# A change to a kernel

A Trainium2 kernel in Tile. Each change is traced through the code before it is run; then its result is given, and at the end why.

## The inputs

From the reference program:

~~~python
D_MODEL = 2048
BATCH = 1
SEQ = 256
DEPTH = 1
HEAD_DIM = 128
ATTN_GROUPS = ((128, 1), (512, 4), (2048, 16))
N_GROUPS = 3
ATTN_HEADS_PER_GROUP = 8
ATTN_QKV_WIDTH = N_GROUPS * ATTN_HEADS_PER_GROUP * HEAD_DIM
ATTN_OUT_WIDTH = ATTN_HEADS_PER_GROUP * HEAD_DIM
HGRN_HEADS = 8
HGRN_KEY_DIM = 128
HGRN_VAL_DIM = 128
HGRN_WIDTH = HGRN_HEADS * HGRN_KEY_DIM
HGRN_CHUNK = 64
ROPE_THETA = 10000.0
NORM_EPS = 1e-6
D_FF = -(-8 * D_MODEL // (3 * 256)) * 256
IN_COLS = 3 * ATTN_QKV_WIDTH + 4 * HGRN_WIDTH + 2 * D_MODEL
kernel_name = "hybrid_dilated_attn_hgrn2_gated_block"
_drawn_inputs = setup_inputs
def setup_inputs(seed: int = 0) -> dict:
    key = jax.random.key(seed)
    ks = jax.random.split(key, 16)
    f32 = jnp.float32
    def w(k, shape, fan_in):
        return jax.random.normal(k, shape, f32) * (fan_in ** -0.5)
    def gain(k, shape):
        return 1.0 + 0.02 * jax.random.normal(k, shape, f32)
    return {
        "x": jax.random.normal(ks[0], (BATCH, SEQ, D_MODEL), f32),
        "w_in": w(ks[1], (DEPTH, D_MODEL, IN_COLS), D_MODEL),
        "w_attn_branch": w(ks[2], (DEPTH, ATTN_OUT_WIDTH, D_MODEL), ATTN_OUT_WIDTH),
        "w_hgrn_branch": w(ks[3], (DEPTH, HGRN_HEADS * HGRN_VAL_DIM, D_MODEL), HGRN_HEADS * HGRN_VAL_DIM),
        "w_mix_out": w(ks[4], (DEPTH, D_MODEL, D_MODEL), D_MODEL),
        "hgrn_lower_bounds": 0.1 * jax.random.normal(ks[5], (DEPTH + 1, HGRN_WIDTH), f32),
        "hgrn_norm_gain": gain(ks[6], (DEPTH, HGRN_HEADS * HGRN_VAL_DIM)),
        "norm_mix_pre": gain(ks[7], (DEPTH, D_MODEL)),
        "norm_mix_post": gain(ks[8], (DEPTH, D_MODEL)),
        "w_ffn_gate_up": w(ks[9], (DEPTH, D_MODEL, 2 * D_FF), D_MODEL),
        "w_ffn_down": w(ks[10], (DEPTH, D_FF, D_MODEL), D_FF),
        "norm_ffn_pre": gain(ks[11], (DEPTH, D_MODEL)),
        "norm_ffn_post": gain(ks[12], (DEPTH, D_MODEL)),
    }
def setup_inputs(seed=0):
    import zlib
    import numpy as np
    out = dict(_drawn_inputs(seed))
    spreads = {}
    factors = {'hgrn_lower_bounds': 5.505,
     'hgrn_norm_gain': 3.56,
     'norm_mix_post': 3.467,
     'norm_ffn_pre': 3.494,
     'norm_ffn_post': 5.042}
    for name, (base, spread) in spreads.items():
        noise = np.random.default_rng([zlib.crc32(name.encode()), seed]).standard_normal(out[name].shape)
        drawn = base * np.exp(spread * noise) if base else spread * noise
        out[name] = __import__('jax').numpy.asarray(drawn.astype(out[name].dtype))
    for name, factor in factors.items():
        out[name] = (out[name] * factor).astype(out[name].dtype)
    return out
~~~

## The kernel

This version passes the check below. Parts that the changes do not touch are left out, as marked.

~~~python
from collections import deque
from contextlib import ExitStack
from itertools import product
import numpy as np
import concourse.bacc as bacc
import concourse.bass as bass
import concourse.tile as tile
from concourse import mybir
from concourse._compat import with_exitstack
from concourse.bass_utils import run_bass_kernel_spmd
from concourse.masks import make_identity
F32 = mybir.dt.float32
# ... lines 13 to 17 left out
P = 128
S = 256
D = 2048
KD = D // P
# ... lines 22 to 28 left out
COL_Q, COL_K, COL_V = 0, 3072, 6144
COL_QR, COL_FR, COL_IR, COL_GR = 9216, 10240, 11264, 12288
COL_GA, COL_GB = 13312, 15360
H7 = (0, 1, 2)
PLAIN = [(m, 0) for m in range(KD // 2)]
GATE_UP = [(3, 0), (4, 0), (0, 1), (5, 0), (1, 1), (6, 0), (2, 1), (7, 0)]
FOUR = [(4, 0), (0, 1), (5, 0), (1, 1), (6, 0), (2, 1), (3, 1), (7, 0)]
MIX = [
    [(2, 0), (3, 0), (4, 0), (0, 1), (5, 0), (6, 0), (1, 1), (7, 0)],
    [(2, 0), (3, 0), (0, 1), (4, 0), (1, 1), (5, 0), (6, 0), (7, 0)],
]
GATE_UP3 = [(3, 0), (4, 0), (0, 2), (5, 0), (1, 1), (6, 0), (2, 2), (7, 0)]
# ... lines 41 to 48 stand in the diff
        self.xs, self.evac = xs, evac
        self.pre, self.mid, self.post = pre, mid, post
        self.per = 4 if kind == "W" else 2
        self.width = 1024 // self.per
        self.steps = nk // self.per
        self.banks = None
class Wide:
    def __init__(self, w, cols, order, xs, seven, evac, flip, prep=None, pre=None, mid=None,
                 turn=None, halves=False):
        self.w, self.cols, self.order, self.xs, self.seven = w, cols, order, xs, seven
        self.evac, self.flip, self.prep, self.pre, self.mid = evac, flip, prep, pre, mid
        self.turn, self.halves, self.post = turn, halves, None
        self.last7 = max((i for i, (m, s) in enumerate(order) if s), default=None)
        self.bank, self.open, self.rest = {}, set(), None
# ... lines 63 to 71 left out
def tile_hybrid_block(ctx: ExitStack, tc: tile.TileContext, t, out):
    nc = tc.nc
    PSUM = bass.MemoryType.PSUM
    cpool = ctx.enter_context(tc.tile_pool(name="cpool", bufs=1, reuse_waits="tile"))
    stream = ctx.enter_context(tc.tile_pool(name="stream", bufs=1, reuse_waits="tile"))
    rpool = ctx.enter_context(tc.tile_pool(name="rpool", bufs=1, reuse_waits="tile"))
    hpool = ctx.enter_context(tc.tile_pool(name="hpool", bufs=1, reuse_waits="tile"))
    accp = ctx.enter_context(tc.tile_pool(name="accp", bufs=4, space=PSUM))
    auxp = ctx.enter_context(tc.tile_pool(name="auxp", bufs=4, space=PSUM))
    ctx.enter_context(tc.manual_schedule())
    serial = [0]
    def nm(s):
        serial[0] += 1
        return f"{s}_{serial[0]}"
    def rslot(s):
        return rpool.tile([P, 1024], F32R, tag="r", bufs=16, name=nm(s))
    def hslot(s):
        return hpool.tile([P, 2, 512], F32, tag="h", bufs=4, name=nm(s))
# ... lines 90 to 93 left out
    def p3(s, dtype, n, bufs, tag=None):
        return wide_pool[-1].tile([P, n], dtype, tag=tag or s, bufs=bufs, name=nm(s))
    def small(s, n=8, bufs=6):
        return cpool.tile([P, n], F32, tag=f"small{n}", bufs=bufs, name=nm(s))
    def mm(ps, lhsT, rhs, start, stop):
        nc.tensor.matmul(ps, lhsT, rhs, start=start, stop=stop, skip_group_check=True)
# ... lines 100 to 103 left out
        nc.scalar.activation(y, ss, AF.Ln, scale=1.0 / n, bias=bias[0])
        nc.scalar.activation(y, y, AF.Exp, scale=-0.5)
# ... lines 106 to 131 left out
    colg = cpool.tile([P, 48], F32, name="colg")
    r1c = cpool.tile([P, 2], F32, name="r1c")
# ... lines 134 to 138 left out
    dram = ctx.enter_context(
        tc.tile_pool(name="dram", bufs=1, space=bass.MemoryType.DRAM, reuse_waits="tile")
    )
    ph1 = ExitStack()
    kp = ph1.enter_context(tc.tile_pool(name="kp", bufs=1, reuse_waits="tile"))
    amask = kp.tile([P, 2, 512], F32, name="amask")
# ... lines 145 to 148 left out
    ph0 = ExitStack()
    wide_pool = [ph0.enter_context(tc.tile_pool(name="p0", bufs=1, reuse_waits="tile"))]
    cs = wide_pool[0].tile([P, 2, S], F32, name="cs")
    gainr = []
    fp = []
# ... lines 154 to 160 stand in the diff
        ph0.close()
        wide_pool.pop()
        fp.append(ph1.enter_context(tc.tile_pool(name="fp", bufs=1, reuse_waits="tile")))
        attnT.append(Split("attnT", 8))
        recT.append(Split("recT", 8))
    blocks, chunks, wides, steps = [], [], [], []
    items_pre = {}
    items, slots, loaded = [], [], [0]
    def add(*args, **kw):
        b = Block(*args, **kw)
        blocks.append(b)
        for c in range(b.steps):
            j = len(chunks)
            if c % 2 == 0:
# ... lines 175 to 191 stand in the diff
        wides.append(b)
        for i in range(len(b.order)):
            n = len(steps)
            slots.append(lambda n=n: load_wide(n))
            items.append((steps, n, len(slots) - 1))
            steps.append([b, i, None, None])
# ... lines 198 to 201 left out
    def raw_slot():
        return stream.tile([P, 2048], F32, tag="raw", bufs=N_RAW, name=nm("raw"))
    def load_pair(j):
        raw = raw_slot()
        for i in range(2):
            b, c = chunks[j + i][:2]
            dst = chunks[j + i][2] = raw[:, i * 1024 : (i + 1) * 1024]
            rows = b.per * P
            src = b.w[c * rows : (c + 1) * rows, b.col : b.col + b.width]
            nc.sync.dma_start(
                dst.rearrange("p (k c) -> p k c", k=b.per),
                src.rearrange("(k p) c -> p k c", p=P),
            )
    def load_wide(n, pieces=None):
        b, i = steps[n][:2]
        m, by7 = b.order[i]
        if steps[n][2] is None:
            steps[n][2] = raw_slot()
        raw = steps[n][2]
        if by7 == 2:
            pieces = ((0, (1,)), (1, (0, 1)))
            nc.sync.dma_start(raw[:, :512], pre[n][:, :512])
        for g, ks in pieces or ((0, (0, 1)), (1, (0, 1))):
            at = g * 1024 + ks[0] * 512
            src = b.w[
# ... lines 227 to 232 left out
    pre, pre_in = {}, {}
    def weight_sums(jobs):
        def pieces(n):
            b, i = steps[n][:2]
            m = b.order[i][0]
            return [
                b.w[(2 * m + k) * P : (2 * m + k + 1) * P, b.cols[g] : b.cols[g] + 512]
                for g, k in product(range(2), repeat=2)
            ]
        def copy(n, lo):
            if lo == 0:
                pre[n] = dram.tile([P, 2048], F32, name=nm("presum"))
            r = pieces(n)
            for at, q in ((1, 0), (2, 0), (0, 1), (3, 3))[lo : lo + 2]:
                nc.gpsimd.dma_start(pre[n][:, at * 512 : (at + 1) * 512], r[q])
        def add(n, to, src):
            nc.gpsimd.dma_start(pre[n][:, to * 512 : (to + 1) * 512], src, accum_op=OP.add)
        stages = (
            (lambda n: copy(n, 0), lambda n: copy(n, 2)),
            (lambda n: add(n, 1, pieces(n)[1]), lambda n: add(n, 2, pieces(n)[2])),
            (lambda n: add(n, 0, pre[n][:, 1024:1536]),),
            (lambda n: add(n, 3, pre[n][:, :512]),),
        )
        for at in range(len(jobs) + 3):
            for lag in (3, 2, 1, 0):
                for part in stages[lag]:
                    if 0 <= at - lag < len(jobs):
                        part(jobs[at - lag])
                    yield
            yield
            yield
    def weight_sums_beside(jobs, slot):
        for n in jobs:
            x = [slot("pre") for _ in range(2)]
            b, i = steps[n][:2]
            m = b.order[i][0]
            r = [x[g][:, c * 512 : (c + 1) * 512] for g, c in ((0, 1), (0, 0), (1, 0), (1, 1))]
            for q, (g, k) in enumerate(product(range(2), repeat=2)):
                rows = slice((2 * m + k) * P, (2 * m + k + 1) * P)
                nc.gpsimd.dma_start(r[q], b.w[rows, b.cols[g] : b.cols[g] + 512])
            for _ in range(4):
                yield
            for at, (to, by) in enumerate(((2, 0), (0, 1), (1, 2), (3, 1))):
                nc.vector.tensor_add(r[to], r[to], r[by])
                if at % 2:
                    yield
            pre[n] = dram.tile([P, 2048], F32, name=nm("presum"))
            for g in range(2):
                nc.gpsimd.dma_start(pre[n][:, g * 1024 : (g + 1) * 1024], x[g])
            for _ in range(3):
                yield
# ... lines 284 to 289 left out
    def ahead_of_time(i):
        kind, n = items[i][:2]
# ... lines 292 to 298 left out
    def split(i):
        if i < len(items):
            kind, n = items[i][:2]
            (split_wide if kind is steps else split_chunk)(n)
# ... lines 303 to 307 left out
    def multiply(i):
        kind, n = items[i][:2]
# ... lines 310 to 336 left out
    def multiply_chunk(j, sides=(0, 1)):
        b, c = chunks[j][:2]
        wh, wl = (w.rearrange("p (k c) -> p k c", k=b.per) for w in chunks[j][3:])
        if b.banks is None:
            b.banks = [acc_bank() for _ in range(2)]
        for s in sides:
            if s == 1 and c == 0 and b.mid:
                b.mid()
            for kk in range(b.per):
                k = b.per * c + kk
                first, last = k == 0, k == b.nk - 1
                xh, xl, both = b.xs(k)
# ... lines 349 to 356 left out
                pair = [(b.banks[s], h, both), (b.banks[s][:, :S], l, xh)]
                for i, (ps, x, y) in enumerate(pair if k % 2 == 0 else pair[::-1]):
                    mm(ps, x, y, first and i == 0, last and i == 1)
    def split_wide(n):
# ... lines 361 to 399 left out
        steps[n][3] = hi, lo, high, low
    def below(s):
        return p3(s, F32R, 1536, 4, "d")
    def sum_slot():
        return p3("sum", F32, 1536, 3 if fp else 1)
    def multiply_wide(n, sides=(0, 1), groups=(0, 1), between=lambda: None):
        b, i = steps[n][:2]
        m, by7 = b.order[i]
        def bank(key, side):
            if key not in b.bank:
                b.bank[key] = acc_bank() if b.flip != (side == 1) else aux()
            return b.bank[key]
        def prod(key, x, w, j, last=False):
            ps = bank(key, 0 if type(key) is tuple else 1)
            wh, wl = (v[:, j * 512 : (j + 1) * 512] for v in w)
            mm(ps, x[0], wh, key not in b.open, False)
            mm(ps, x[0], wl, False, False)
            mm(ps, x[1], wh, False, last)
            b.open.add(key)
        def act_of(s, k):
            return [x[:, s * P : (s + 1) * P] for x in b.xs(2 * m + k)[:2]]
        w = steps[n][3]
        if not by7:
            if n == 0:
                for g, k, s in product(range(2), repeat=3):
                    prod((s, g), act_of(s, k), w, 2 * g + k)
                between()
                return
            for s in sides:
                for g in groups:
                    for k in range(2):
                        prod((s, g), act_of(s, k), w, 2 * g + k, i == len(b.order) - 1 and k == 1)
                if s == 0:
# ... lines 433 to 436 left out
        prod((0, 1), act_of(0, 1), t, 3)
        prod("p1", act_of(0, 0), t, 2, last)
        prod((0, 0), sums(3), t, 1)
        prod("p6", sums(1), t, 0, last)
        between()
        prod("p5", sums(0), d, 1, last)
        prod("p7", sums(2), d, 0, last)
        prod((1, 1), act_of(1, 1), d, 2)
    def gather_first(b):
# ... lines 446 to 448 left out
        e, x = b.rest, b.bank
# ... lines 450 to 452 left out
    def gather_second():
# ... lines 454 to 457 left out
        e, x = b.rest, b.bank
# ... lines 459 to 462 left out
    def complete(b, key):
        add_to = nc.vector.tensor_add if key[1] else nc.vector.tensor_sub
        add_to(b.rest[key], b.bank[key], b.rest[key])
# ... lines 466 to 481 left out
    def pair_sums(src, out, slot, pairs=H7):
# ... lines 483 to 495 left out
    class Split:
        def __init__(self, s, nk, slot=rslot):
# ... lines 498 to 500 left out
        def __call__(self, k):
            x = self.slots[k // 2]
            both = self.flat[k // 2][:, k % 2 * 512 : k % 2 * 512 + 512]
# ... lines 504 to 532 left out
    def transpose_in(src, gcol, dst, c, apart=False):
        ps = []
        for k in (2 * c, 2 * c + 1):
            if apart or not ps:
                bank = aux()
            ps.append(bank[:, :S] if apart else bank[:, (k % 2) * S : (k % 2 + 1) * S])
            for b in range(2):
                nc.tensor.transpose(
                    ps[-1][:, b * P : (b + 1) * P],
                    src[k // 4][:, b, (k % 4) * P : (k % 4 + 1) * P],
                    ident,
                )
        def high(kk):
            k = 2 * c + kk
            nc.scalar.activation(dst(k)[0], ps[kk], AF.Copy, scale=gcol[:, k : k + 1])
        def low(kk):
            k = 2 * c + kk
            nc.vector.scalar_tensor_tensor(
                out=dst(k)[1], in0=ps[kk], scalar=gcol[:, k : k + 1],
                in1=dst.f32(k), op0=OP.mult, op1=OP.subtract,
            )
        if apart:
            return high, low
        high(0), high(1), low(0), low(1)
# ... lines 557 to 570 left out
    evacs, turns, lanes, queue = deque(), deque(), [deque(), deque()], deque()
    back, beside, turned, hold, gathers = deque(), [deque() for _ in BESIDE], deque(), [False], []
# ... lines 573 to 580 left out
    def flush(q):
        while q:
            advance(q)
# ... lines 584 to 590 left out
    def flush_lanes():
        while queue or any(lanes):
            advance_lanes()
    xt = [hslot("x") for _ in range(4)]
    xv = t["x"][0].rearrange("(b p) c -> p b c", p=P)
    xT = Split("xT", KD)
# ... lines 597 to 623 left out
        for _ in range(24):
# ... lines 625 to 630 left out
    def bounds():
        for _ in range(2):
# ... lines 633 to 636 left out
        nc.vector.tensor_copy(colg[:, 16:48], ps[:, 16:48])
        l0, l1 = colg[:, 32:40], colg[:, 40:48]
# ... lines 639 to 649 left out
        nc.vector.tensor_scalar(lb1, lb, -1.0, 1.0, op0=OP.mult, op1=OP.add)
        ready.add("lb")
    def keep_warm(n):
        ps = aux()
        for _ in range(n):
            mm(ps, warm[:, :P], warm, True, True)
    def start():
        keep_warm(WARM)
        ps = aux()
        nc.tensor.transpose(ps[:, :16], rowg[:16], ident[:16, :16])
        nc.vector.tensor_copy(colg[:, :16], ps[:, :16])
        high, low = transpose_in(xt, colg, xT, 0, True)
        for kk in range(2):
            high(kk)
            low(kk)
            split_first(0, kk)
        keep_warm(BRIDGE)
        transpose_in(xt, colg, xT, 1)
        split_first(0, 2)
        split_first(0, 3)
        lanes[0].append(opening())
        lanes[1].append(bounds())
    def more_x(c):
        if 0 < c < KD // 2 - 1:
            transpose_in(xt, colg, xT, c + 1)
        if c == 2:
            lanes[1].append(pair_sums(xT, x7, lambda: rslot("so"), range(4)))
    fT, staysT, movesT, gN, iN = {}, {}, {}, {}, {}
    def turned_inputs():
        planes = {}
        for half, name in product(range(2), "fq"):
            planes[name, half] = rslot("planes").bitcast(U16)
            for z in range(2):
                c = slice(z * 512, (z + 1) * 512)
                nc.sync.dma_start_transpose(
                    planes[name, half][:, z * 1024 : (z + 1) * 1024].rearrange("p (n t) -> p n t", n=4),
                    waits[name, half][:, c],
# ... lines 687 to 693 left out
        def join(copy, half, z, to, c, plane):
            copy(
                to.bitcast(U16).rearrange("p (h t z) -> p z h t", h=4, z=2)[:, z],
                plane[:, z * 1024 : (z + 1) * 1024]
                .rearrange("p (h c t) -> p c h t", h=4, c=2)[:, c],
            )
        while not fp:
            yield
        for half in range(2):
            f, stays, moves = fT[half], staysT[half], movesT[half] = [fslot(n) for n in ("f", "st", "mv")]
            for z in range(2):
                for c in range(2):
                    join(nc.scalar.copy, half, z, f[:, c * 512 : (c + 1) * 512], c, planes["f", half])
                for c, to in enumerate((stays, moves)):
                    join(nc.vector.tensor_copy, half, z, to[:, 512:], c, planes["q", half])
                yield
            by_head = f.rearrange("p (c h t) -> p h c t", c=2, h=4)
            for h in range(4):
                g = 4 * half + h
                nc.vector.tensor_scalar(
                    by_head[:, h], by_head[:, h], lb1[:, g : g + 1], lb[:, g : g + 1],
                    op0=OP.mult, op1=OP.add,
                )
            lanes[0].append(recurrence(half))
            for _ in range(11):
                yield
        nc.sync.dma_start(amask, t["amask"])
    def totals(b, then):
        while "r1c" not in ready:
            yield
        keys = ((0, 0), (0, 1), (1, 0), (1, 1))
        if b.rest:
            for key in keys:
                complete(b, key)
            yield
        for key in keys:
            then(key, b.rest[key] if b.rest else b.bank[key])
# ... lines 731 to 733 left out
    def stored(names, func):
        def ev(b):
            def then(key, src):
                s, g = key
                e = b.rest[key]
                nc.scalar.activation(e, src, func, scale=r1c[:, s : s + 1])
                if names[g] not in waits:
                    waits[names[g]] = dram.tile([S, 512], F32, name=nm("waits"))
                nc.scalar.dma_start(waits[names[g]][s * P : (s + 1) * P, :], e)
            return totals(b, then)
        return ev
    def planes_stored(names, func, then_table=None):
        def ev(b):
            while "r1c" not in ready:
                yield
            for key in ((0, 0), (0, 1), (1, 0), (1, 1)):
                complete(b, key)
            for s, g in product(range(2), repeat=2):
                yield
                e, flat = b.rest[s, g], (ptile("flat") if s else amask[:, g, :]).bitcast(U16)
                nc.scalar.activation(e, e, func, scale=r1c[:, s : s + 1])
                nc.scalar.activation(
                    flat.rearrange("p (z c) -> p z c", z=2),
                    e.bitcast(U16).rearrange("p (c z) -> p z c", z=2), AF.Copy,
                )
                if names[g] not in waits:
                    waits[names[g]] = dram.tile([S, 1024], U16, name=nm("waits"))
                nc.scalar.dma_start(waits[names[g]][s * P : (s + 1) * P, :], flat)
            yield
            if then_table:
                nc.scalar.preload_act_table_set(then_table)
        return ev
    def evac_i(b):
        def then(key, src):
            s, g = key
            if s == 0:
                iN[g] = hslot("v")
            nc.scalar.activation(iN[g][:, s, :], src, AF.Copy, scale=r1c[:, s : s + 1])
        return totals(b, then)
    def evac_g(b):
        def then(key, src):
            s, g = key
            if s == 0:
                gN[g] = hslot("g")
            d = gN[g][:, s, :]
            nc.scalar.activation(d, src, AF.Silu, scale=r1c[:, s : s + 1])
            nc.vector.tensor_mul(d, d, gainr[0][:, g * 512 : (g + 1) * 512])
        return totals(b, then)
    def nslot(s):
        return fslot(s).rearrange("p (b c) -> p b c", b=2)
    def fetch(dst, key, rows, **sizes):
        nc.sync.dma_start(dst, waits[key].rearrange(rows, **sizes))
    def fetch_values(half):
        for g in range(3):
            vN[half, g] = nslot("v")
            fetch(vN[half, g], ("v", g, half), "(j two) c -> j two c", two=2)
    def fetch_gate(key, slot):
        def go():
            gates[key] = slot("gate")
# ... lines 793 to 804 stand in the diff
                nc.scalar.activation(w[o : o + 64], src[n : n + 64], AF.Copy)
            yield
            u = src
            nc.vector.tensor_mul(u, src, by_rows(cos, 2))
            nc.vector.tensor_mul(w, w, by_rows(sin, 2))
# ... lines 810 to 832 stand in the diff
                        mm(ps[:, P * (g + 1) : P * (g + 2)], q[:, h, own], k[:, h, own], True, True)
            yield
            ps, ms = [], []
            for par in range(2):
                p, m = ptile("p"), small("m")
                nc.vector.tensor_tensor_reduce(
                    out=p, in0=scores[par], in1=amask[:, par, :], scale=1.0, scalar=3e38,
                    op0=OP.add, op1=OP.min, accum_out=m[:, 0:1],
                )
                nc.scalar.activation(p, p, AF.Exp, scale=-1.0, bias=m[:, 0:1], accum_out=m[:, 1:2])
# ... lines 843 to 850 left out
            banks = [aux(), aux()]
            for c, (par, p) in product(range(4), enumerate(ps)):
                at = c % 2 * S + par * P
                nc.tensor.transpose(
                    banks[c // 2][:, at : at + P], p[:, c * P : (c + 1) * P], ident
                )
            yield
            for p, bank in zip(ps, banks):
                nc.scalar.activation(p, bank, AF.Copy)
            yield
            o = aux()
            for c in range(2):
                mm(o[:, :S], vN[half, 0][:, c, hs], ps[0][:, c * S : (c + 1) * S], c == 0, False)
            for c, par in product(range(2, 4), range(2)):
# ... lines 865 to 875 stand in the diff
        ov = o[:, :S].rearrange("p (two j) -> p two j", two=2)
        def high():
            nc.scalar.activation(hi.rearrange("p (j two) -> p two j", two=2), ov, AF.Copy)
        def low():
            nc.vector.tensor_sub(
                lo.rearrange("p (j two) -> p two j", two=2), ov,
                attnT[0].f32(k).rearrange("p (j two) -> p two j", two=2),
            )
        return [high, low]
    def recurrence(half):
        f, stays, moves, g = fT[half], staysT[half], movesT[half], gN[half]
        keys = moves[:, :512], stays[:, :512]
        queries = stays[:, 512:], moves[:, 512:]
        def strided(x, at, *dims):
            x = x[:, :]
            return bass.AP(
                tensor=x.tensor, offset=x.offset + at, ap=[list(x.ap[0])] + [list(d) for d in dims]
# ... lines 893 to 897 left out
        at, ends = (fslot(n) for n in ("at", "end"))
        hl = fp[0].tile([P, 1024], F32R, tag="f", bufs=N_F, name=nm("hl"))
        hl = [(hl[:, :512], hl[:, 512:])]
        nc.gpsimd.memset(at, 0.0)
        hold[0] = True
        if half == 0:
            nc.vector.tensor_copy(onesr, ones)
        for c in range(2):
            nc.vector.tensor_scalar(keys[c], chunk(f, c), -1.0, 1.0, op0=OP.mult, op1=OP.add)
        used, end = 0, f
        def high(c, n):
            nc.scalar.activation(hl[c][0], ends[:, n * 512 : (n + 1) * 512], AF.Copy)
        def low(c, n):
            nc.vector.tensor_sub(
                hl[c][1], ends[:, n * 512 : (n + 1) * 512], hl[c][0].bitcast(F32)
            )
        def added(c):
            ps = aux()
            for n in range(2):
                mm(ps, onesr, hl[c][n], n == 0, n == 1)
# ... lines 918 to 922 left out
                ps.rearrange("p (e t) -> p e t", e=4),
            )
        yield
        for c in range(2):
# ... lines 927 to 933 stand in the diff
        for c in range(2):
            nc.vector.tensor_mul(queries[c], queries[c], chunk(f, c))
        low(1, 1)
        yield
# ... lines 938 to 952 left out
        for lev, w in enumerate((*LEVELS, 64)):
# ... lines 954 to 957 left out
            for h in range(4) if w > 1 else ():
                mm(
# ... lines 960 to 968 left out
            for x, l, r, c in ((keys[1], slice(0, w), 1, 1), (queries[0], slice(w, 2 * w), 0, 0)):
# ... lines 970 to 1003 left out
        for h in range(4):
            hs = slice(h * P, (h + 1) * P)
            mm(ps[:, hs], keys[0][:, hs], queries[1][:, hs], True, True)
        for h in range(4):
            hs = slice(h * P, (h + 1) * P)
# ... lines 1009 to 1016 left out
        for h in range(4):
            hs = slice(h * P, (h + 1) * P)
            mm(o[0][:, hs], a0[:, hs], v[:, 0, hs], True, True)
            mm(o[1][:, hs], a2[:, hs], v[:, 0, hs], True, False)
            mm(o[1][:, hs], at[:, 512 + h * P : 512 + (h + 1) * P], v[:, 1, hs], False, True)
        yield
        ss, rr = small("ss"), small("rr")
        for i in range(2):
            junk = ptile("junk")
            for h in range(4):
                hs = slice(h * P, (h + 1) * P)
                nc.scalar.activation(
                    junk[:, hs], o[i][:, hs], AF.Square,
# ... lines 1030 to 1034 left out
        rt = fslot("rt").rearrange("p (b c) -> p b c", b=2)
        for i in range(2):
            for h in range(4):
                hs = slice(h * P, (h + 1) * P)
                nc.vector.scalar_tensor_tensor(
                    out=rt[:, i, hs], in0=o[i][:, hs], scalar=rr[:, 4 * i + h : 4 * i + h + 1],
                    in1=g[:, i, hs], op0=OP.mult, op1=OP.mult,
# ... lines 1042 to 1044 left out
        for j in range(2):
            ps = aux()
            for h in range(2):
                for i in range(2):
                    hs = slice((2 * j + h) * P, (2 * j + h + 1) * P)
                    nc.tensor.transpose(
                        ps[:, h * S + i * P : h * S + (i + 1) * P], rt[:, i, hs], ident
                    )
            recT[0].put(2 * half + j, ps.rearrange("p (h t) -> p h t", h=2))
# ... lines 1054 to 1068 stand in the diff
        def go(banks):
            part[j] = rslot("part").bitcast(F32).rearrange("p (b c) -> p b c", b=2)
            for i in range(2):
                nc.vector.tensor_mul(part[j][:, i, :], banks[i], gates["r", j][:, i, :])
                yield
        return go
    def evac_attn_branch(j):
        def go(banks):
            if not yT:
                yT.append(Split("yT", KD))
            y = gates["a", j]
            for i in range(2):
                nc.vector.tensor_mul(y[:, i, :], banks[i], y[:, i, :])
                nc.vector.tensor_add(y[:, i, :], y[:, i, :], part[j][:, i, :])
                yield
            turns.append(yT[0].turned(y, 2 * j, 2))
        return go
    zg, hx, gpost, zss = {}, {}, [], []
    h_t, hT = {}, []
    def begin_mix():
        flush(evacs)
        nc.scalar.preload_act_table_set("natural_log_exp_and_others")
        zss.append(small("zss"))
        for j in range(2):
            gpost.append(rslot("gpost").bitcast(F32))
# ... lines 1094 to 1097 left out
        for j in range(4):
            hx[j] = rslot("hx").bitcast(F32).rearrange("p (b c) -> p b c", b=2)
# ... lines 1100 to 1134 left out
    def turn_side(m, s):
# ... lines 1136 to 1142 left out
        for kk in range(2):
            k = 2 * m + kk
            nc.scalar.activation(
                hT[0](k)[0][:, t], ps[:, kk * P : (kk + 1) * P], AF.Copy,
                scale=colg[:, 16 + k : 17 + k],
# ... lines 1148 to 1212 left out
    def more_h(c):
# ... lines 1214 to 1220 left out
        if c == 4:
            lanes[1].append(pair_sums(hT[0], h7, lambda: rslot("so"), range(5)))
    def second_norm():
# ... lines 1224 to 1236 left out
        ready.add("r2")
    def end_phase1():
        ph1.close()
        p3 = ctx.enter_context(tc.tile_pool(name="p3", bufs=1, reuse_waits="tile"))
        wide_pool.append(p3)
    act_t, h7 = [], {}
    def turn_act(u):
# ... lines 1244 to 1247 left out
                turned[s].bitcast(U16).rearrange("p (c z) -> p z c", z=2), AF.Copy,
            )
        for s in range(2):
            for z in range(2):
                nc.sync.dma_start_transpose(
                    turned[z].bitcast(U16).rearrange("p (k t) -> p k t", k=4)[:, :, s * P : (s + 1) * P],
                    flat[s].bitcast(U16)[:, z * 512 : (z + 1) * 512],
                )
        yield
        yield
        x = rslot("act").bitcast(F32)
        words = x.bitcast(U16).rearrange("p (n z) -> p z n", z=2)
        for z in range(2):
            nc.scalar.activation(words[:, z, :], turned[z].bitcast(U16), AF.Copy)
        act_t.append(dram.tile([P, 1024], F32, name=nm("acts")))
        nc.scalar.dma_start(act_t[-1], x)
    act_in, prepared = [], [0]
    def fetch_act(upto):
        while len(act_in) <= min(upto, 2 * len(act_t) - 1, KF // 2 - 1):
            x = rslot("act").bitcast(F32)
# ... lines 1268 to 1270 left out
    def evac_first(b):
# ... lines 1272 to 1275 left out
        for s in range(2):
            nc.scalar.activation(g[s], b.bank[s, 0], AF.Silu, scale=r2c[:, s : s + 1])
        yield
        for s in range(2):
            nc.vector.tensor_mul(u[s], b.bank[s, 1], g[s])
        turns.append((g, u))
    def evac_ffn(b):
        e = b.rest
        for key in ((0, 0), (0, 1), (1, 0), (1, 1)):
            complete(b, key)
            s, g = key
            if g == 0:
                nc.scalar.activation(e[key], e[key], AF.Silu, scale=r2c[:, s : s + 1])
# ... lines 1289 to 1292 left out
    def begin_down():
        nc.scalar.preload_act_table_set("natural_log_exp_and_others")
        fss.append(small("fss"))
        for j in range(2):
            fpost.append(rslot("fpost").bitcast(F32))
# ... lines 1298 to 1341 left out
    def so_far_of(ss, i):
        b = small("base")
        nc.vector.tensor_reduce(
            b[:, 0:1], ss[:, 4 * i : 4 * i + 3], op=OP.add, axis=mybir.AxisListType.X
        )
        nc.vector.tensor_scalar(b[:, 0:1], b[:, 0:1], 1.0 / D, EPS, op0=OP.mult, op1=OP.add)
# ... lines 1348 to 1350 left out
    def finish(i, j):
# ... lines 1352 to 1359 left out
        def store(j, lo=0, hi=512, eng=nc.sync):
            z = fz[j][:, i, lo:hi]
            nc.vector.scalar_tensor_tensor(
                out=z, in0=z, scalar=r3, in1=h_t[j][:, i, lo:hi], op0=OP.mult, op1=OP.add
            )
            eng.dma_start(out[0, i * P : (i + 1) * P, j * 512 + lo : j * 512 + hi], z)
        rsqrt_mean(r3, sq, D, bases[i])
        store(0, 0, 128)
        store(0, 128, 512, nc.scalar)
        store(1)
# ... lines 1370 to 1378 stand in the diff
            advance_lanes()
    def begin_wides():
        flush(lanes[0])
        flush(evacs)
        while 1 not in h7:
            advance(lanes[1])
    def more_y(c):
        if c == 3:
            lanes[1].append(y_sums())
    def y_sums():
# ... lines 1389 to 1397 stand in the diff
    early = [
        ("g", "g", COL_GR, 512),
        (("q", 0), ("q", 1), COL_QR, 512),
        (("f", 0), ("f", 1), COL_FR, 512),
# ... lines 1402 to 1407 stand in the diff
    for n, (k0, k1, col, step) in enumerate(early):
        ev = {
            "i": evac_i, "g": evac_g,
# ... lines 1411 to 1438 stand in the diff
                       lambda k: yT[0].after(turns)(k), lambda m: y7[m], evac_mix, j == 0,
                       pre=begin_mix if j == 0 else None)
        if j == 0:
            wides[-1].post = lambda c: flush(turns) if c == 1 else None
# ... lines 1443 to 1445 left out
    add_wide_block(w, (0, FF), PLAIN, lambda k: hT[0](k), None, evac_first, True, mid=more_h)
    spare = wides[-1], 0
    for j in range(1, 11):
        add_wide_block(w, (512 * j, FF + 512 * j), (GATE_UP4 if j > 1 else GATE_UP3) if j < 3 else GATE_UP5, lambda k: hT[0](k),
                       lambda m: h7[m], evac_ffn, j % 2 == 0,
                       pre=begin_wides if j == 1 else None, turn=1)
    for j in range(2):
        add_wide_block(t["w_ffn_down"][0], (1024 * j, 1024 * j + 512), DOWN[j], act,
                       lambda m: a7[m], evac_down, j % 2 == 1, prep=prep_act,
                       pre=begin_down if j == 0 else None, turn=3 if j == 0 else None)
# ... lines 1456 to 1465 stand in the diff
    load_wide(0, ((1, (0,)), (1, (1,))))
    loaded[0] = 1
    for j in range(1, 4):
        if j < 3:
            load_upto(j)
        load_x(j)
    start()
    split(1)
    load_upto(AHEAD + N_RAW - 1)
    for i in range(len(items)):
        kind, n, _ = items[i]
        b, c = kind[n][:2]
        wide = kind is steps
        if wide:
            now[0] = b
        if c == 0 and b.pre:
            b.pre()
        if not wide and n in items_pre:
            items_pre[n]()
        if together <= i < together + 5:
            if i == together:
                flush(evacs)
# ... lines 1488 to 1495 left out
        if b.post:
            b.post(c)
        advance(evacs)
        if wide and c == b.turn:
            flush(evacs)
            turned.append(turn_act(turns.popleft()))
        advance(turned)
        for _ in range(2):
# ... lines 1504 to 1508 left out
        if c == (len(b.order) if wide else b.steps) - 1:
            evacs.append(b.evac(b if wide else b.banks))
            if wide:
                advance(evacs)
# ... lines 1513 to 1529 left out
def _tables():
# ... lines 1531 to 1536 left out
    amask = np.full((P, 2, 512), 1e30, np.float32)
# ... lines 1538 to 1550 left out
def kernel(**inputs):
# ... lines 1552 to 1558 left out
    for name, a in arrays.items():
        args[name] = nc.dram_tensor(
# ... lines 1561 to 1567 left out
~~~

## The check

Each version is built for the chip and then run in the instruction-level simulator with its race detector on. The run must end, and the outputs must be finite and agree with the reference within bounds. A version can fail by a data race, a semaphore race, a deadlock, NaN or inf, wrong values, a read of memory that it has not written, or a refusal by the build. The simulator fills memory that was never written with NaN and refuses most reads of bytes that still belong to an earlier tile. Tile gives a tile its slot at its first write; tiles of one tag take their slots in the order in which the code first writes them, while other ready work may be reordered; a deadlock over slots is found when the kernel is built.

## Change 1, to the kernel above

~~~diff
--- before.py
+++ after.py
@@ -41,8 +41,9 @@
 GATE_UP4 = [(4, 0), (5, 0), (0, 2), (6, 0), (1, 1), (2, 2), (3, 1), (7, 0)]
 GATE_UP5 = [(5, 0), (6, 0), (0, 2), (2, 2), (1, 1), (4, 2), (3, 1), (7, 0)]
 DOWN = [[(m, m in by7) for m in range(KF // 2)] for by7 in (range(4, 20, 3), (2, 4, 7, 10, 13, 16, 18))]
-ADDING, QUIET, BESIDE = 36, 9, (118, 122, 166, 181)
-N_F, N_RAW, N_SPLIT, AHEAD, WARM, BRIDGE = 17, 3, 3, 2, 8, 6
+ADDING, QUIET, FETCH, BESIDE = 36, 10, 12, (114, 118, 166, 181)
+SETS = (10,0,0,0,0)
+N_F, N_RAW, N_SPLIT, AHEAD, WARM, BRIDGE = 16, 3, 3, 2, 8, 6
 class Block:
     def __init__(self, kind, w, nk, col, xs, evac, pre=None, mid=None, post=None):
         self.kind, self.w, self.nk, self.col = kind, w, nk, col
@@ -154,7 +155,7 @@
     def fslot(s):
         return fp[0].tile([P, 1024], F32, tag="f", bufs=N_F, name=nm(s))
     def ptile(s):
-        pool, n = (wide_pool[-1], 2) if wide_pool else (fp[0], 5)
+        pool, n = (wide_pool[-1], 2) if wide_pool else (fp[0], 7)
         return pool.tile([P, 512], F32, tag="p", bufs=n, name=nm(s))
     def end_phase0():
         flush(evacs)
@@ -175,17 +176,14 @@
                 slots.append(lambda j=j: load_pair(j))
             items.append((chunks, j, len(slots) - 1))
             chunks.append([b, c, None, None, None])
-    def add_wide(w, nk, col, xs, ev, post=None):
-        for i in range(2):
-            add("W", w, nk, col + 256 * i, xs, both_halves(ev, i), post=post if i == 0 else None)
-    def both_halves(ev, i):
+    def both_halves(ev):
         def go(banks):
             s = ptile("sum").rearrange("p (h t) -> p h t", h=2)
             for n, ps in enumerate(banks):
                 nc.scalar.activation(s[:, n, :], ps[:, S:], AF.Copy)
             for n, ps in enumerate(banks):
                 nc.vector.tensor_add(s[:, n, :], ps[:, :S], s[:, n, :])
-            yield from ev(i, s)
+            yield from ev(s)
         return go
     def add_wide_block(*args, **kw):
         b = Wide(*args, **kw)
@@ -793,12 +791,13 @@
             fetch(gates[key], key, "(b p) c -> p b c", p=P)
         return go
     qkT, vN = {}, {}
-    def evac_rope(key, tab, then=None):
+    def evac_rope(kind, pair, g, tab, then=None):
         cos = tabs[:, tab, :]
         sin = tabs[:, tab + 1, :]
-        def ev(i, src):
-            if i == 0:
-                qkT[key] = fslot("qk").rearrange("p (h t) -> p h t", h=4)
+        def ev(src):
+            if kind == "q":
+                both = fslot("qk").rearrange("p (z h t) -> p z h t", z=2, h=2)
+                qkT["q", pair, g], qkT["k", pair, g] = both[:, 0], both[:, 1]
             yield
             w = ptile("w").rearrange("p (h t) -> p h t", h=2)
             for o, n in ((0, 64), (64, 0)):
@@ -810,23 +809,24 @@
             if not then:
                 yield
             nc.vector.tensor_add(
-                qkT[key][:, 2 * i : 2 * i + 2, :].rearrange("p h (two j) -> p h two j", two=2),
+                qkT[kind, pair, g].rearrange("p h (two j) -> p h two j", two=2),
                 u.rearrange("p h (j two) -> p h two j", two=2),
                 w.rearrange("p h (j two) -> p h two j", two=2),
             )
-            if i == 1 and then:
+            if then:
                 then()
         return ev
-    attnT, recT, heads = [], [], ([], [])
+    attnT, recT = [], []
     def attention():
         while queue:
-            half, h = queue.popleft()
-            hs = slice(h * P, (h + 1) * P)
+            pair, h = queue.popleft()
+            half, head = pair // 2, 2 * pair + h
+            hs = slice(head % 4 * P, (head % 4 + 1) * P)
             scores = [aux(), aux()]
             for par, ps in enumerate(scores):
                 own = slice(par * P, (par + 1) * P)
                 for g in range(3):
-                    q, k = qkT["q", half, g], qkT["k", half, g]
+                    q, k = qkT["q", pair, g], qkT["k", pair, g]
                     if g == 0:
                         mm(ps[:, :S], q[:, h, own], k[:, h, :], True, True)
                     else:
@@ -865,11 +865,10 @@
                 at = c % 2 * S + par * P
                 mm(o[:, par * P : (par + 1) * P], vN[half, c - 1][:, par, hs],
                    ps[1][:, at : at + P], False, c == 3)
-            heads[half].append(h)
-            if half == 0 and len(heads[0]) == 4:
+            if head == 3:
                 fetch_values(1)
             yield
-            for part in attended(4 * half + h, o):
+            for part in attended(head, o):
                 part()
     def attended(k, o):
         hi, lo, _ = attnT[0](k)
@@ -927,7 +926,7 @@
             nc.vector.tensor_mul(chunk(ends, c), queries[c], keys[c])
         high(0, 0)
         yield
-        hl.append([fp[0].tile([P, 512], F32R, tag="p", bufs=5, name=nm("hl")) for _ in range(2)])
+        hl.append([fp[0].tile([P, 512], F32R, tag="p", bufs=7, name=nm("hl")) for _ in range(2)])
         low(0, 0)
         high(1, 1)
         yield
@@ -1054,15 +1053,6 @@
             yield
         ready.add(("rec", half))
     gates = {}
-    def evac_gate(key):
-        def go(banks):
-            d = gates[key] = hslot("gate")
-            for i in range(2):
-                nc.scalar.activation(
-                    d[:, i, :], banks[i], AF.Sigmoid, scale=r1c[:, i : i + 1]
-                )
-                yield
-        return go
     yT = []
     part = {}
     def evac_rec_branch(j):
@@ -1370,9 +1360,9 @@
         store(2, eng=nc.scalar)
         store(3)
     w_in = t["w_in"][0]
-    def start_attention(half):
+    def start_attention(pair):
         def go():
-            queue.extend((half, h) for h in range(4))
+            queue.extend((pair, h) for h in range(2))
         return go
     def begin_branches():
         while ("rec", 1) not in ready:
@@ -1389,9 +1379,10 @@
         while not {0, 1} <= yT[0].there:
             yield
         yield from pair_sums(yT[0], y7, lambda: rslot("so"), (0, 1))
-    def make_room(c):
+    def last_heads(c):
         if c == 2:
-            flush(evacs)
+            flush_lanes()
+        if c == 3:
             for q in beside:
                 flush(q)
             end_phase1()
@@ -1402,6 +1393,7 @@
         (("r", 0), ("r", 1), COL_GB, 512),
         (("r", 2), ("r", 3), COL_GB + 1024, 512),
         (("a", 0), ("a", 1), COL_GA, 512),
+        (("a", 2), ("a", 3), COL_GA + 1024, 512),
     ]
     early += [(("v", g, 0), ("v", g, 1), COL_V + 1024 * g, 512) for g in range(3)]
     early += [("i", "i", COL_IR, 512)]
@@ -1411,28 +1403,25 @@
             "q": planes_stored((k0, k1), AF.Silu, "sigmoid_and_others"),
             "f": planes_stored((k0, k1), AF.Sigmoid),
         }.get(k0[0]) or stored((k0, k1), AF.Copy if k0[0] == "v" else AF.Sigmoid)
-        add_wide_block(w_in, (col, col + step), FOUR if n in (4, 6, 8) else GATE_UP if n else PLAIN, xT,
+        add_wide_block(w_in, (col, col + step), FOUR if n in (4, 6, 9) else GATE_UP if n else PLAIN, xT,
                        lambda m: x7[m], ev, n % 2 == 0, mid=more_x if n == 0 else None, halves=n == 0)
-    for half in range(2):
-        for g in range(3):
-            c = 1024 * g + 512 * half
-            add_wide(w_in, KD, COL_Q + c, xT, evac_rope(("q", half, g), 0),
-                     post=(lambda c: end_phase0() if c == 2 else None) if half == g == 0 else None)
-            if g == 2 and half == 0:
-                items_pre[len(chunks)] = lambda: fetch_values(0)
-            add_wide(w_in, KD, COL_K + c, xT, evac_rope(("k", half, g), 2,
-                     start_attention(half) if g == 2 else None))
-    for j in range(6):
+    for pair, g in product(range(4), range(3)):
+        c = 1024 * g + 256 * pair
+        if (pair, g) == (0, 2):
+            items_pre[len(chunks)] = lambda: fetch_values(0)
+        add("W", w_in, KD, COL_Q + c, xT, both_halves(evac_rope("q", pair, g, 0)),
+            post=(lambda c: end_phase0() if c == 2 else None) if pair == g == 0 else None)
+        add("W", w_in, KD, COL_K + c, xT, both_halves(
+            evac_rope("k", pair, g, 2, start_attention(pair) if g == 2 else None)))
+    for j in range(8):
         key, slot = (("r", j), nslot) if j < 4 else (("a", j - 4), hslot)
-        items_pre[len(chunks) + 12 + 2 * j] = fetch_gate(key, slot)
-    for j in range(2, 4):
-        add("N", w_in, KD, COL_GA + 512 * j, xT, evac_gate(("a", j)))
+        items_pre[len(chunks) - FETCH + 2 * j] = fetch_gate(key, slot)
     for j in range(4):
         add("N", t["w_hgrn_branch"][0], 8, 512 * j, lambda k: recT[0](k), evac_rec_branch(j),
             pre=begin_branches if j == 0 else None)
     for j in range(4):
         add("N", t["w_attn_branch"][0], 8, 512 * j, lambda k: attnT[0](k), evac_attn_branch(j),
-            pre=flush_lanes if j == 0 else None, post={0: make_room, 1: more_y}.get(j))
+            post={0: last_heads, 1: more_y}.get(j))
     for j in range(2):
         last_mix = len(wides)
         add_wide_block(t["w_mix_out"][0], (1024 * j, 1024 * j + 512), MIX[j],
@@ -1456,10 +1445,15 @@
     wides[len(early) - 1].pre = lambda: turned.append(turned_inputs())
     wides[-3].post = lambda c: fetch_act(c // 2) if c in (1, 3) else None
     kept = [n for n, (b, i, *_) in enumerate(steps) if b.order[i][1] == 2]
-    back.append(weight_sums(kept[:9]))
+    kept = deque(kept)
+    share = [[kept.popleft() for _ in range(n)] for n in SETS]
+    back.append(weight_sums(share[0]))
     for n, q in enumerate(beside):
-        slot = fslot if n > 1 else lambda s: rslot(s).bitcast(F32)
-        q.append(weight_sums_beside(kept[9 + 5 * n : 14 + 5 * n], slot))
+        slot = fslot if BESIDE[n] > 140 else lambda s: rslot(s).bitcast(F32)
+        q.append(weight_sums_beside(share[1 + n], slot))
+    for n in kept:
+        b, i = steps[n][:2]
+        b.order = list(b.order); b.order[i] = (b.order[i][0], 1)
     load_x(0, 0, 256)
     load_wide(0, ((0, (0,)), (0, (1,))))
     load_x(0, 256, 512)
~~~

### Trace

1. Hunks in order.
- Constants: QUIET 10, new FETCH 12, BESIDE moved, SETS added, N_F 17 to 16.
- `ptile`: tag "p" in `fp`, 5 to 7 slots; `hl` follows.
- `add_wide` removed; `both_halves` takes one 256-column block.
- `evac_rope`: keyed (kind, pair, g); one "qk" slot holds q and k of two heads.
- `attention`: queue of (pair, h); `fetch_values(1)` at head 3.
- `evac_gate` removed; ("a",2) and ("a",3) join `early` and are fetched.
- `make_room` becomes `last_heads`; the `pre=flush_lanes` goes.
- The q/k loop is by pair; gate fetches are at `len(chunks) - FETCH + 2 * j`.
- `kept`: 10 steps presummed, the others rewritten to kind 1.

2. Space in `fp`. A "p" tile is 512*4 = 2048 bytes, so two more take 4096. An "f" tile is 4096, and one fewer gives 4096 back. The net is zero.

3. Are the new "qk" shapes right? `fslot` is 1024 words, split z=2, h=2, leaving t=256. `qkT[kind, pair, g]` is [P,2,256], and the source `s` is [P,2,256]. Attention reads `q[:, h, own]` with h in 0..1. The q block of a (pair, g) is added before its k block, and evacuations leave in order, so the k entry exists. The value slice uses head%4: pair 1, h 1 is head 3, pair 3, h 1 is head 7, which is slice 3 again. All agree with the weight columns `1024 * g + 256 * pair`.

4. Gates. The early list is g, q, f, r0, r2, a0, a2, v0, v1, v2, i: eleven. `stored` writes `waits["a",2]` and `waits["a",3]`. Fetch keys are chunks 84, 86, ..., 98, and `fetch_gate` names the same keys. The first recurrence-branch chunk is 96 and its first evacuation comes at 100, after ("r",0) at 84. The last fetch (98) precedes the attention branch at 112. Key 16 for `fetch_values(0)` does not collide.

5. The flip parity of the "i" block changes, so its four tuple banks lie in `accp`. Does chunk 0 starve? `totals` runs `complete` for all four keys at its first advance, which follows directly for a wide block (`if wide: advance(evacs)`). The banks have all their readers before chunk 0 multiplies.

6. `kept`: GATE_UP3 gives 2, GATE_UP4 gives 2, eight GATE_UP5 give 24, so 28. Ten are popped and 18 become kind 1. The m values are 0, 2, 4; `pair_sums(hT[0], h7, ..., range(5))` covers them. `last7` tests truthiness only, so it stays valid. The empty `share` lists make generators that end at once. The body of `split_wide` is left out; whether its slots suit five kind-1 steps in a row is not visible.

7. `last_heads`: the attention branch j=0 has nk=8, per=2, so chunk c reads heads 2c and 2c+1. Heads 6 and 7 are read at c=3, after `flush_lanes()` in the post of c=2. Heads 4 and 5 come from pair 2, queued about 24 chunks earlier than pair 3 (chunk 98). `end_phase1` at c=3 closes `fp`, which holds the r gates. `evac_rec_branch(3)` is appended at chunk 111, advances at 112 and 113, and ends at 114. Chunk 115 closes the pool after its last reader.

8. Attention now starts far earlier. Who writes `amask` before its first read? `planes_stored` uses `amask[:, g, :]` as the s=0 staging plane for q and f. The true mask arrives only by `nc.sync.dma_start(amask, t["amask"])` at the end of `turned_inputs`. That generator is advanced by the one visible `advance(turned)` per item.
- `fp` is filled by `end_phase0` at chunk 2, whose post precedes that advance.
- Chunk 2: half 0, z=0. Chunk 3: z=1. Eleven yields occupy chunks 4 to 14.
- Chunk 15: half 1, z=0. Chunk 16: z=1. Eleven yields occupy 17 to 27.
- Chunk 28: the mask DMA is written.

9. When is the mask read? A W block has 16/4 = 4 chunks. The pair-0, g=2 k block is block 5, chunks 20 to 23. The g=2 q block, appended at 19, uses advances 20, 21, 22 and ends at 23. The k evacuation then runs at 24 (up to the first yield of `ev`), at 25 (up to the yield after the rotated copies), and at 26. There `if not then: yield` is skipped and `start_attention(0)` fills the queue. Before the change, this block ended at chunk 47, giving a queue near 50, well past 28.

10. `attention` issues the scores, yields once, then does `in1=amask[:, par, :]`. With two lane advances in an item the mask read is at chunk 26; with one it is at 27. The DMA is at 28. Tile orders the later DMA behind the earlier read as a WAR, which keeps the stale bytes in that read.

11. Could something delay attention to 28? The body of `advance_lanes` and the five lines under `for _ in range(2):` are left out. `hold[0] = True` belongs to `recurrence`, and no printed line reads it. In the printed lines the recurrences are appended at chunks 4 and 17, and the added "p" slots suit an attention overlapping a recurrence. No printed line holds the queue.

12. What is in the stale mask? The last writer is the f block, s=0. `flat.rearrange("p (z c) -> p z c", z=2)` puts the 512 low half-words of sigmoid outputs first. Read as fp32, these 256 words per row have nearly random exponents; about one in 256 is all ones, hence NaN or inf, roughly one per row. The add puts it in `p`, the Exp carries it on, and the P·V matmul spreads it over the output of head 0.

13. Slots of tag "f" around chunk 16: recurrence 0 up to 7, half 1's 3, "qk" 2, values 3, so 15 of 16. Later, half 1's 7, "qk" 4 and values 3 make 14. No cycle shows.

14. Weighing: the column map, gates, pools and the moved flush close. The fault found is the mask read at chunk 26 or 27 against its load at 28, a margin of one or two items that unseen lane code could still change. The stale bytes are written memory of the same tile, so neither the uninitialised check nor the race detector should object. The forecast is NaN from the masked scores, with finite wrong values next.

Verdict before the run: it produces NaN or inf (chance of passing: 41 in 100).

### Result

The version produced NaN or inf.

~~~text
NonfiniteError: amask_105 has 150 nan elements, 0.2288818359375%
~~~

## Trying a fix

Steps 8 to 12 found it: `amask_105` is the mask tile. Its 150 NaNs at 0.2288818359375% mean 65536 elements, one `amask[:, par, :]` plane of 128 by 512. The load must precede attention; its staging use ends with the early q and f blocks.

~~~diff
--- before.py
+++ after.py
@@ -696,4 +696,5 @@
                 .rearrange("p (h c t) -> p c h t", h=4, c=2)[:, c],
             )
+        nc.sync.dma_start(amask, t["amask"])
         while not fp:
             yield
@@ -716,5 +717,4 @@
             for _ in range(11):
                 yield
-        nc.sync.dma_start(amask, t["amask"])
     def totals(b, then):
         while "r1c" not in ready:
~~~

The load is now written at chunk 0, after the q and f evacuations have issued their stores from `amask` and before any queue of heads exists. Tile makes it wait for those stores, and attention waits for it. No slot is added. The risk is another fault behind the NaN: the left-out lane code with recurrence and attention overlapping, the five kind-1 steps in a row, or a left-out use of `amask` as scratch. These seem less likely than a pass. Chance of passing: 77 in 100.

The patched version passed the check.

The run confirms that with the load written before `while not fp:` the masked scores stay finite and every check passes; the patched version was not run on a chip. The patch cures the fault and gives up no part of the change. Just after that wait would be another place, still well ahead of the first heads. The run also ends the forecast's doubts about left-out lines, for this check.

## Why change 1 failed

The rule that decides the case: Tile orders a load and a read of one tile by the order in which the code issues them, so a read issued first keeps the earlier contents. It follows from the code; the message names the tensor and counts its NaNs, but does not give the order. Before the change the queue filled near chunk 50, and this distance alone protected the read. A chip would be harmed too: the wrong order is in the program itself, and non-mask bytes would enter the scores (not run).

The trace in hindsight. The forecast and its cause were right. Steps 8 to 10 decided it, and step 12 predicted the kind of bytes. That they are the f block's is likely; the message does not name the writer. Step 11 rested on the left-out lane code, and the result settles that doubt: the read came first. Step 13's slot sum partly rests on left-out lines of the recurrence. Step 6's doubt about the slots for five kind-1 steps in a row ended with the first run's build, where a deadlock over slots is found; the patched version ran through them and passed. No second fault showed.

To carry over. When a change moves a consumer earlier, and a constant buffer doubles as staging space until a late load, count the scheduling steps to that load and to the first read. Tile's dependencies follow the order in which the code issues the two.
